# A change to a kernel

A Trainium2 kernel in raw Bass. Each change is traced through the code before it is run; then its result is given, and at the end why.

## The inputs

From the reference program:

~~~python
D_MODEL = 1024
BATCH = 1
SEQ = 256
DEPTH = 1
D_MIX = 1024
HG_HEADS = 4
HG_KDIM = 128
HG_VDIM = 128
HG_WIDTH = HG_HEADS * HG_VDIM
HG_CHUNK = 64
SW_HEADS = 4
SW_HDIM = 64
SW_WIDTH = SW_HEADS * SW_HDIM
SW_PATTERNS = ((128, 1), (512, 4), (2048, 16))
SW_BLOCK = 128
RK_HEADS = 4
RK_HDIM = 64
RK_WIDTH = RK_HEADS * RK_HDIM
RK_DECAY_LORA = 64
RK_AAA_LORA = 64
RK_MV_LORA = 32
RK_GATE_LORA = 128
RK_GN_EPS = 64e-5
HG_IN = 4 * HG_WIDTH
SW_IN = 3 * SW_WIDTH
RK_IN = 3 * RK_WIDTH + RK_DECAY_LORA + RK_AAA_LORA + RK_GATE_LORA
N_IN = HG_IN + SW_IN + RK_IN
D_FF = 2816
CONV_W = 3
PLE_DIM = 256
NORM_EPS = 1e-6
MEM_LEN = 256
EPS = 1e-6
NEG_INF = -1e30
CONV_WIDTH = 512
CONV_KERNEL = 31
NSA_HEADS = 8
HEAD_DIM = 64
NSA_WIDTH = NSA_HEADS * HEAD_DIM
NSA_KV_GROUPS = 2
HEADS_PER_GROUP = NSA_HEADS // NSA_KV_GROUPS
KV_WIDTH = NSA_KV_GROUPS * HEAD_DIM
MIX_WIDTH = CONV_WIDTH + NSA_WIDTH
ROT_DIM = HEAD_DIM // 4
ROPE_THETA = 500000.0
CMP_BLOCK = 32
CMP_STRIDE = 16
def setup_inputs(seed=0):
    out = dict(first_inputs(seed))
    for name, value in second_inputs(seed + 1).items():
        if name != "x":
            out[name + "_2"] = value
    return out
def setup_inputs(seed=0):
    import zlib
    import numpy as np
    out = dict(_drawn_inputs(seed))
    spreads = {}
    factors = {'norm_mix_g': 3.71,
     'norm_ffn_g': 4.109,
     'norm_ple_g': 8.0,
     'final_norm_g': 2.787,
     'hgrn_gnorm_g': 7.196,
     'rwkv_w2': 8.0,
     'rwkv_a0': 4.623,
     'rwkv_a2': 5.119,
     'rwkv_k_k': 6.656,
     'rwkv_k_a': 4.307,
     'rwkv_ln_w': 8.0,
     'rwkv_ln_b': 8.0,
     'ffn_conv_b': 4.439,
     'mix_norm_g_2': 5.917,
     'conv_dw_b_2': 3.35,
     'conv_ln_g_2': 6.249,
     'conv_ln_b_2': 7.512,
     'cmp_pos_2': 8.0,
     'cmp_b1_2': 8.0,
     'cmp_b2_2': 8.0,
     'mem_q_norm_g_2': 8.0,
     'mem_kv_norm_g_2': 8.0,
     'peer_norm_g_2': 8.0,
     'peer_w_q_2': 4.173,
     'peer_sub_keys_2': 4.145,
     'peer_u_2': 4.582,
     'peer_v_2': 4.157,
     'final_norm_g_2': 2.823}
    for name, (base, spread) in spreads.items():
        noise = np.random.default_rng([zlib.crc32(name.encode()), seed]).standard_normal(out[name].shape)
        drawn = base * np.exp(spread * noise) if base else spread * noise
        out[name] = jnp.asarray(drawn.astype(out[name].dtype))
    for name, factor in factors.items():
        out[name] = (out[name] * factor).astype(out[name].dtype)
    return out
~~~

## The kernel

This version passes the check below. Parts that the changes do not touch are left out, as marked.

~~~python
import concourse.bass as bass
import numpy as np
from concourse import mybir
from contextlib import ExitStack
F32 = mybir.dt.float32
F32R = mybir.dt.float32r
BF16 = mybir.dt.bfloat16
I32 = mybir.dt.int32
U32 = mybir.dt.uint32
ALU = mybir.AluOpType
ACT = mybir.ActivationFunctionType
AX = mybir.AxisListType
P = 128
T = 256
TT = T // P
D = 1024
KD = D // P
CW = 512
UNIT = 1024
UNITS = 4
EPS = 1e-6
# ... lines 22 to 30 left out
CONV_K, CONV_T = 31, 4
CONV_PE = 20
NSA_H, NSA_G, NSA_D = 8, 2, 64
CMP_B, CMP_S = 32, 16
N_CMP = (T - CMP_B) // CMP_S + 1
ROPE_HALF = 8
ROPE_THETA = 500000.0
MEM_H = 4
PEER_H, PEER_K, PEER_TOP = 8, 128, 16
N_RET = PEER_H * PEER_TOP
LEVELS = 6
MASKS = LEVELS + 5
# ... lines 43 to 48 stand in the diff
                "rrmmmhhrrmmrrrddddhdrdhrrhddrhhrddhhhhddhhhddhdrhddhhhrrhhhhrhhhrdhhdhdddddhhhhddhdddhhddddrdrddddhd"
                "drhrdrdrdhdhrddddhrhrddddhddddrdrdddhrrrrhddrddhdrhrhhrhrdhddddddrddddhddddddddrddddddddrrdddddrdddd"
                "ddddddddddddrhm")
MEMORY_ORDER = ("dddnddddndddndndddddddaaddabbdddaabddabdddbaddbdaddaabeebbbedffeddddfddeddfddddddfedddfeeffddeeffddddddd"
                "dddddddddddddddddddddabef")
BY_HALVES = ((0, 0), (0, 1), (1, 0), (1, 1), (0, 2), (0, 3), (1, 2), (1, 3))
LAST_QUARTER_LAST = ((0, 0), (0, 1), (1, 0), (1, 1), (0, 2), (1, 2), (0, 3), (1, 3))
MIXERS_2_ORDER = ("nnddnddddddqnnddnddddnqddnddddddddddddddddddddddddkkcqqdddkdddddddddqdkkqdddddddddqtddkkkdddddcckqkd"
                  "dddkkdqkkkctkqkdddccqkckqdqkdtdtkkdctdqqttttttdcktktddtqdctttttctkdddtcddqqktkttdtdkqdcdddcqtttttkdq"
                  "ctdcqtttkcttkkcctcccqqddttckddcqkkqttttkccctctttqttqqcktttdtqttttttddddttdcttccccccccdktckdqddddddkc"
                  "qdqcccckccqdcddddccdkkckqttqcddddkddckccqqqkcckktqcqcq")
STREAM = {}
# ... lines 61 to 66 left out
N_CHUNKS = _at
def columns_plan():
    plan, at = {}, 0
    for name, n in (("norm_mix_g", 8), ("norm_ffn_g", 8), ("norm_ple_g", 8), ("rwkv_mu", 8), ("rwkv_w0", 2),
# ... lines 71 to 74 left out
                    ("peer_norm_g_2", 8), ("final_norm_g", 8), ("eps", 1), ("gn_eps", 1), ("one", 1)):
# ... lines 76 to 80 left out
def shape_constants():
# ... lines 82 to 84 left out
    first = []
# ... lines 86 to 89 left out
    first.append(np.eye(P))
    same = i[:, None] // RK_C == i[None] // RK_C
    first.append(same & (i[:, None] < i[None]))
    first.append(same & (i[:, None] <= i[None]))
    first.append(i[:, None] // RK_N == i[None] // RK_N)
    first.append(from_left_to_right(RK_C))
    first.append(np.broadcast_to(np.arange(D) % HG_C != 0, (P, D)))
# ... lines 97 to 102 left out
    first.append(np.stack([i < RK_N, i >= RK_N], 1))
# ... lines 104 to 107 left out
    second.append(np.broadcast_to(inv, (P, ROPE_HALF)))
    join = lambda parts: np.ascontiguousarray(np.concatenate([np.asarray(a, np.float32) for a in parts], 1))
    return join(always), join(first), join(second)
CONSTS = shape_constants()
class Lane:
# ... lines 113 to 117 left out
    def wait(self, *needs):
        for need in needs:
            if need is None or need[1] <= 0:
                continue
            sem, value = need
            if self.known.get(id(sem), 0) < value:
                self.known[id(sem)] = value
                self.steps.append(lambda e, sem=sem, value=value: e.wait_ge(sem, value))
    def do(self, f, *needs, own=None):
        self.wait(*needs)
        if self.chained if own is None else own:
            self.wait(self.now())
        self.n += 1
        self.last[self.strand] = self.n
        self.steps.append(lambda e: f(e).then_inc(self.sem, 1))
        return self.now()
    def quiet(self, f, *needs):
        self.wait(*needs)
        self.steps.append(f)
# ... lines 137 to 139 left out
class Banks:
    def __init__(self, pairs):
        self.pairs, self.free, self.strand = pairs, [()] * (2 * len(pairs)), "main"
        self.turn = {"main": 0}
        self.range = {"main": (4, 4)}
    def take(self, n=1):
        lo, count = self.range[self.strand]
        turn = self.turn[self.strand]
        if n == 2 and turn % 2:
            turn += 1
        at = lo + turn % count
        self.turn[self.strand] = turn + n
        needs = [x for b in range(at, at + n) for x in self.free[b]]
        return at, self.pairs[at // 2][:, at % 2 * 512:(at % 2 + n) * 512], needs
    def release(self, at, n, *tokens):
        for b in range(at, at + n):
            self.free[b] = tokens
def build(nc, stream, cols, rows, consts0, consts1, consts2, x, mem, positions, small_w, cmp_w1, cmp_w2, peer_keys, p_t, out):
    ctx = ExitStack()
    with ctx:
        def sb(name, shape, dt=F32):
            return ctx.enter_context(nc.sbuf_tensor(name, shape, dt))
        def sem(name):
            return ctx.enter_context(nc.semaphore(name))
        raw = [sb(f"raw{i}", [P, UNIT]) for i in range(UNITS)]
# ... lines 165 to 169 left out
        xn = sb("xn", [P, TT, D])
        col = sb("col", [P, N_COLS])
        row = sb("row", [P, D])
        ident_iota = sb("ident_iota", [P, 2 * P])
        picks = sb("picks", [P, 3, T])
        ss = sb("ss", [P, 40])
        ident, iota = ident_iota[:, 0:P], ident_iota[:, P:2 * P]
# ... lines 177 to 179 left out
        banks = Banks([ps_chunk[0][:, :], ps_chunk[1][:, :], misc[:, 0:1024], misc[:, 1024:2048]])
        s_w = [sem(f"s_w{i}") for i in range(UNITS)]
        s_hi1, s_hi = sem("s_hi1"), sem("s_hi")
        s_lo1, s_lo = sem("s_lo1"), sem("s_lo")
# ... lines 184 to 192 left out
        def c(name, i=0, n=1):
            return col[:, COLS[name][0] + i:COLS[name][0] + i + n]
        def r(plan, name):
            at, n = plan[name]
            return row[:, at:at + n]
        memory_of = ExitStack()
        places = {}
        def phase(name, *tensors):
            memory_of.close()
            for key, shape, dt in tensors:
                places[key] = memory_of.enter_context(nc.sbuf_tensor(f"{name}_{key}", shape, dt))
# ... lines 204 to 223 left out
        def mm(out, lhsT, rhs, start=True, stop=True):
            return lambda e: e.matmul(out, lhsT, rhs, start=start, stop=stop, skip_group_check=True)
        def interleave(until=None, **strands):
            live = [name for name in strands if name not in through]
            for name in live:
                if name not in rows_at:
                    banks.range[name], banks.turn[name], rows_at[name] = strands[name][:2], 0, 0
# ... lines 231 to 236 left out
            while live and until not in through:
                for name in list(live):
                    switch(name)
                    for _ in range(strands[name][3]):
                        if name in live and next(strands[name][2], "end") == "end":
                            live.remove(name)
                            through.append(name)
# ... lines 244 to 246 left out
        def weave(order, **strands):
            for name, (lo, n, _) in strands.items():
                banks.range[name], banks.turn[name], rows_at[name] = (lo, n), 0, 0
# ... lines 250 to 267 left out
                lane.strand = "main"
                lane.last["main"] = lane.n
        through = []
        rows_at = {"main": 0}
        def rows_from(base):
            moved, rows_at[banks.strand] = base != rows_at[banks.strand], base
            return pe.now() if moved else None
        sent = {}
        def load(name, dst, src, *needs):
            if name not in sent:
                sent[name] = [sem("s_load_" + name), 0]
            group = sent[name]
            group[1] += 16
# ... lines 281 to 293 stand in the diff
                    e.wait_ge(s_lo1, i * UNITS + (q + 1 - UNITS))
                    e.wait_ge(s_lo, i * UNITS + (q + 1 - UNITS))
                    put(q, i * UNITS + q)
        sp.wait(*have_x)
        sp.steps.append(feed)
        def over_chunks(lane, first, count, body):
            def run(e):
                n, end = first, first + count
                while n < end and (n == first or n % 2):
                    body(e, n % 2, n, n // 2)
                    n += 1
                pairs = (end - n) // 2
# ... lines 306 to 313 left out
            lane.steps.append(run)
        widths = {STREAM["w_in token"][0] + 2: RK_H * RK_N, STREAM["w_in_2 token"][0] + 1: 280}
        def split_hi(e, q, n, width=CW):
            e.wait_ge(s_w[q], n * 16 + 16)
            for part, used_up, made in ((0, s_use1, s_hi1), (1, s_use, s_hi)):
                if not isinstance(n, int) or UNITS * n + q >= 2:
                    e.wait_ge(used_up, n * UNITS + (q - 1))
                s = slice(part * CW, part * CW + width)
                e.activation(w_hi[q % 2][:, s], raw[q][:, s], ACT.Copy).then_inc(made, 1)
        def split_lo(e, q, n, parts=(0, 1), width=CW):
            for part, high, made in [((0, s_hi1, s_lo1), (1, s_hi, s_lo))[i] for i in parts]:
                e.wait_ge(high, n * UNITS + (q + 1))
                s = slice(part * CW, part * CW + width)
                e.tensor_tensor(w_lo[q % 2][:, s], raw[q][:, s], w_hi[q % 2][:, s].bitcast(F32),
                                ALU.subtract).then_inc(made, 1)
        halves_of_unit = ((0, s_lo1, s_use1), (1, s_lo, s_use))
        split_ahead = [1]
        def split_chunks(first, count, act_hooks=(), dve_hooks=(), more=0, ahead=2, act_lead={}, dve_lead={}):
            begin = split_ahead[0]
            split_ahead[0] = ahead
            for lane, split, hooks, lead in ((act, split_hi, act_hooks, act_lead), (dve, split_lo, dve_hooks, dve_lead)):
# ... lines 335 to 352 left out
                def run(e, body=body, split=split, hooks=hooks):
# ... lines 354 to 356 left out
                    if pairs > 2:
                        for _ in range(2):
# ... lines 359 to 377 left out
                lane.steps.append(run)
            chunk_at[0] = first + count
        def product3(e, o, stationary, moving, start, stop, low_x=None):
            for i, (a, b) in enumerate(((0, 0), (1, 0), (0, 1)) if low_x is None else ((0, 0), (0, 1), (1, 0))):
                if i == 2 and low_x is not None:
# ... lines 383 to 400 left out
        def multiply(name, token_major, by_k=(), between=None):
# ... lines 402 to 404 left out
            def first_two(e, slot, n):
# ... lines 406 to 412 left out
                for o, w in units:
                    for part, _, used_up in halves_of_unit:
# ... lines 415 to 465 left out
        def woven_split(u, second=True):
# ... lines 467 to 470 left out
            act.quiet(lambda e: split_hi(e, u % UNITS, u // UNITS, width))
            pool.quiet(lambda e: split_lo(e, u % UNITS, u // UNITS, (0,), width))
            if second:
                dve.quiet(lambda e: split_lo(e, u % UNITS, u // UNITS, (1,), width))
        def woven_products(u, n, q, part, some, token_major, ps, left, x_made=None, tile_end=False):
            width = widths.get(n, CW)
            w = (w_hi[u % 2], w_lo[u % 2])
            _, made, used_up = halves_of_unit[part]
# ... lines 479 to 501 left out
            pe.quiet(run)
        def woven_first_two(u, ps, left, by_k, i):
# ... lines 504 to 517 left out
            pe.quiet(high if i < 4 else low)
        def woven_first_halves(u, ps, left, by_k, i):
# ... lines 520 to 537 left out
            pe.quiet((high((0,), (0, 1, 2, 3)), high((1,), (0, 1, 2, 3)), high((0, 1), (4, 5)), high((0, 1), (6, 7)),
                      low(0, 0), low(0, 1), low(1, 0), low(1, 1))[i])
        def dense(first, count, token_major, evac, *needs, by_k=(), pairs=1, func=lambda n: ACT.Copy, midway=None,
# ... lines 541 to 547 left out
            def evacuate(u):
                n, q = divmod(u, UNITS)
                width = widths.get(n, CW)
                for b in ((0, 1) if token_major and q == UNITS - 1 else (q // 2,) if not token_major and q % 2 else ()):
                    s = slice(b * CW, b * CW + width)
# ... lines 553 to 565 left out
                    if scale is None:
                        act.quiet(run)
                    elif token_major:
                        act.quiet(lambda e, run=run, b=b: run(e, scale=scale[0](b)), *scale[1])
                    else:
                        dve.quiet(by_token, *scale[1])
                        if func(n) != ACT.Copy:
                            scaled_at[0] += 1
                            act.quiet(in_place)
# ... lines 575 to 593 left out
            for u in units:
# ... lines 595 to 603 left out
                while scale is not None and u % UNITS == UNITS - 1 and not scale[1]:
# ... lines 605 to 634 left out
        PART, BIAS, ROOT, INV = 0, 4, 6, 8
        diagonal = picks[:, 0, :].rearrange("p (t n) -> p t n", t=TT)
        s_part, s_sum = sem("s_part"), sem("s_sum_h")
        parts_made, sums_made = [0], [0]
        def square(t, cols, at, *needs):
            return act.do(lambda e: e.activation(xn[:, t, cols], h[:, t, cols], ACT.Square, accum_out=ss[:, at:at + 1]),
                          *needs, own=False)
        def prepare_root():
            act.quiet(lambda e: e.activation(ss[:, 15:16], c("one"), ACT.Sqrt))
        def inverse_root(squared, bias, *needs, scale=1.0 / D):
            made = []
            for t in range(TT):
                root = act.do(lambda e, t=t: e.activation(ss[:, ROOT + t:ROOT + t + 1], ss[:, 2 + t:3 + t], ACT.Sqrt,
                                                          scale=scale, bias=bias(t)), squared[t](), *needs, own=False)
                dve.do(lambda e, t=t: e.reciprocal(ss[:, INV + t:INV + t + 1], ss[:, ROOT + t:ROOT + t + 1]), root)
                made.append(dve.do(lambda e, t=t: e.tensor_scalar(diagonal[:, t, :], ident, ss[:, INV + t:INV + t + 1],
                                                                  None, ALU.mult)))
            return made
        def keep_warm(n):
            at, ps, free = banks.take()
            pe.wait(*free)
            for _ in range(n):
                pe.quiet(mm(ps[:, 0:P], ident, ident))
            banks.release(at, 1)
        half_bias = lambda t: ss[:, BIAS + t:BIAS + t + 1]
        def scaled_x(src, gain, diagonals):
            taken = [banks.take() for _ in range(KD // 2)]
            place = lambda k: (2 * (k // 4) + k % 2, k // 2 % 2)
            turned = [None] * KD
            for k0 in (0, 4):
                for t in range(TT):
                    for k in (k0, k0 + 2, k0 + 1, k0 + 3):
                        b, i = place(k)
                        _, ps, free = taken[b]
                        turned[b] = pe.do(mm(ps[:, (2 * i + t) * P:(2 * i + t + 1) * P], src[:, t, k * P:(k + 1) * P],
                                             diagonal[:, t, :]), diagonals[t], *free)
            by_k = []
            for k in range(KD):
                b, i = place(k)
                by_k += into_x(taken[b][1][:, i * T:(i + 1) * T], k, gain, [turned[b]] + [by_k[k - 2][1] for _ in range(i)])
                if i:
                    banks.release(taken[b][0], 1, by_k[k][1])
            return by_k
        class HalfOfX:
            def __init__(self, src, k0, gain):
                self.src, self.k0, self.gain = src, k0, gain
                kept, banks.strand = banks.strand, "main"
                self.taken = [banks.take() for _ in range(2)]
                banks.strand = kept
                self.high, self.low, self.turned = {}, {}, {}
            def place(self, k):
                b, i = (k - self.k0) % 2, (k - self.k0) // 2
                return b, self.taken[b][1][:, i * T:(i + 1) * T]
            def tiles(self):
                return [self.k0 + i for i in range(4)]
            def turn(self, *ready):
                for t in range(TT):
                    for k in (self.k0, self.k0 + 2, self.k0 + 1, self.k0 + 3):
                        b, o = self.place(k)
                        self.turned[b] = pe.do(lambda e, k=k, t=t, o=o: e.transpose(
                            o[:, t * P:(t + 1) * P], self.src[:, t, k * P:(k + 1) * P], ident),
                            ready[t], *self.taken[b][2])
            def turned_by(self, s_done, s_ready):
                free = [need for b in range(2) for need in self.taken[b][2]]
                def between(e):
                    for sem, value in free:
                        e.wait_ge(sem, value)
                    for t in range(TT):
                        e.wait_ge(s_ready[t], 1)
                        for k in (self.k0, self.k0 + 2, self.k0 + 1, self.k0 + 3):
                            b, o = self.place(k)
                            last = e.transpose(o[:, t * P:(t + 1) * P], self.src[:, t, k * P:(k + 1) * P], ident)
                    last.then_inc(s_done, 1)
                self.turned = {b: (s_done, 1) for b in range(2)}
                return between
            def highs(self):
                for k in self.tiles():
                    b, o = self.place(k)
                    self.high[k] = act.do(lambda e, k=k, o=o: e.activation(x_hi[:, k, :], o, ACT.Copy, scale=self.gain(k)),
                                          self.turned[b], own=False)
            def lows(self, *some):
                for k in some or self.tiles():
                    b, o = self.place(k)
                    self.low[k] = dve.do(lambda e, k=k, o=o: e.scalar_tensor_tensor(
                        out=x_lo[:, k, :], in0=o, scalar=self.gain(k), in1=x_hi[:, k, :].bitcast(F32),
                        op0=ALU.mult, op1=ALU.subtract), self.high[self.k0 + 2 + b], own=False)
                    if k >= self.k0 + 2:
                        banks.release(self.taken[b][0], 1, self.low[k])
# ... lines 723 to 728 left out
        def squares_of_tile(t, at, *needs, scratch=None):
            return act.do(lambda e: e.activation(xn[:, t, :] if scratch is None else scratch, h[:, t, :], ACT.Square,
                                                 accum_out=ss[:, at + t:at + t + 1]), *needs, own=False)
        def turn(srcs, needs, evac, rows_out=P, banks_n=1):
            at, ps, free = banks.take(banks_n)
            for i, s in enumerate(srcs):
                done = pe.do(lambda e, i=i, s=s: e.transpose(ps[0:rows_out, i * P:(i + 1) * P], s, ident),
                             *needs, *free)
            tokens = evac(ps[0:rows_out, 0:len(srcs) * P], done)
            banks.release(at, banks_n, *tokens)
            return tokens
        def into_x(src, k, gain, needs):
            pieces = [src[:, i * T:(i + 1) * T] for i in range(src.shape[1] // T)]
            high = [act.do(lambda e, i=i, piece=piece: e.activation(x_hi[:, k + i, :], piece, ACT.Copy, scale=gain(k + i)),
                           *needs, own=False) for i, piece in enumerate(pieces)]
            return [(high[i], dve.do(lambda e, i=i, piece=piece: e.scalar_tensor_tensor(
                out=x_lo[:, k + i, :], in0=piece, scalar=gain(k + i), in1=x_hi[:, k + i, :].bitcast(F32),
                op0=ALU.mult, op1=ALU.subtract), high[-1], own=False)) for i, piece in enumerate(pieces)]
        def feature_major(src, gain, needs, k0=0, tiles=KD):
            by_k = []
            for b in range(tiles // 2):
                pieces = [src[:, t, k * P:(k + 1) * P] for k in (2 * b, 2 * b + 1) for t in range(TT)]
                def evac(ps, done, b=b):
                    by_k.extend(into_x(ps, k0 + 2 * b, gain, [done]))
                    return (by_k[-1][1],)
                turn(pieces, needs, evac)
            return by_k
        def copy_evac(lane, dst):
            def evac(ps, done):
                if lane is act:
# ... lines 759 to 761 left out
        def softmax_from_psum(products, heads, length, scale, gate, weights, needs, stats):
            n = -(-heads * length // 512)
            at, ps, free = banks.take(n)
# ... lines 765 to 768 left out
            dve.do(lambda e: e.tensor_reduce(top, s, AX.X, ALU.max), done)
            v = dve.do(lambda e: e.tensor_scalar(top, top, scale, -1.0, ALU.mult, ALU.mult))
            yield
            for hd in range(heads):
                a = act.do(lambda e, hd=hd: e.activation(weights[:, hd, :], s[:, hd, :], ACT.Exp, bias=top[:, hd:hd + 1],
                                                         scale=scale, accum_out=den[:, hd:hd + 1]), v, own=False)
            banks.release(at, n, a)
            yield
            v = dve.do(lambda e: e.reciprocal(den, den), a)
            if gate is not None:
# ... lines 779 to 781 left out
        def softmax(products, heads, length, scale, add, mult, gate, weights, needs, stats):
            n = -(-heads * length // 512)
            at, ps, free = banks.take(n)
# ... lines 785 to 790 left out
            banks.release(at, n, read)
            top, den = stats[:, 0:heads], stats[:, heads:2 * heads]
            wide = lambda a: a.unsqueeze(2).broadcast_to([P, heads, length])
            v = dve.do(lambda e: e.tensor_reduce(top, weights, AX.X, ALU.max))
# ... lines 795 to 799 left out
            if mult is not None:
                dve.do(lambda e: e.tensor_tensor(weights, weights,
                                                 mult.unsqueeze(1).broadcast_to([P, heads, length]), ALU.mult))
            dve.do(lambda e: e.tensor_reduce(den, weights, AX.X, ALU.add))
            dve.do(lambda e: e.reciprocal(den, den))
            if gate is not None:
                dve.do(lambda e: e.tensor_tensor(den, den, gate, ALU.mult))
            return dve.do(lambda e: e.tensor_tensor(weights, weights, wide(den), ALU.mult))
        def add_projection(name, by_k=()):
            first, count = multiply(name, True, by_k)
            tile = tiles_made[0]
            parts, sums = parts_made[0], sums_made[0]
            parts_made[0], sums_made[0] = parts + TT, sums + TT
            def add(e, slot, m):
# ... lines 814 to 818 left out
                e.wait_ge(s_part, parts + TT)
                e.tensor_scalar(ss[:, BIAS:BIAS + TT], ss[:, PART:PART + TT], 1.0 / D, EPS, ALU.mult, ALU.add)
# ... lines 821 to 826 left out
            def first_squares(e, slot, m):
                if m == first:
                    e.wait_ge(s_ev, first + 1)
                    for t in range(TT):
                        e.activation(xn[:, t, 0:CW], h[:, t, 0:CW], ACT.Square,
                                     accum_out=ss[:, PART + t:PART + t + 1]).then_inc(s_part, 1)
                    e.activation(ss[:, 15:16], c("one"), ACT.Sqrt)
            split_chunks(first, count, act_hooks=(None, first_squares), dve_hooks=(add,), ahead=1)
            return [(s_sum, sums + t + 1) for t in range(TT)]
        def woven_projection(name, order, x_parts, needs, gain=None, turn_at=(0, 0)):
            first, _ = STREAM[name]
# ... lines 838 to 840 left out
            parts, sums = parts_made[0], sums_made[0]
            parts_made[0], sums_made[0] = parts + (TT if gain is None else 0), sums + TT
# ... lines 843 to 846 left out
            def first_squares(e):
                e.wait_ge(s_ev, first + 1)
                for t in range(TT):
                    e.activation(xn[:, t, 0:CW], h[:, t, 0:CW], ACT.Square,
                                 accum_out=ss[:, PART + t:PART + t + 1]).then_inc(s_part, 1)
            def second_half(e):
                if gain is None:
                    e.wait_ge(s_part, parts + TT)
                    e.tensor_scalar(ss[:, BIAS:BIAS + TT], ss[:, PART:PART + TT], 1.0 / D, EPS, ALU.mult, ALU.add)
                for t in range(TT):
# ... lines 857 to 859 left out
                    if gain is not None and t == 0:
                        split_lo(e, 0, first + 2, (1,))
                e.wait_ge(s_sum, sums + TT)
                e.sem_inc(s_ev, 1)
            for i, (chunk, q) in enumerate(order):
# ... lines 865 to 867 left out
                for part, some in ((0, 0), (1, 0), (0, 1), (1, 1)) if last else ((0, 0), (0, 1), (1, 0), (1, 1)):
# ... lines 869 to 877 left out
                    if (part, some) == (0, 0):
                        if i == end_0:
                            dve.wait(*needs)
                            dve.quiet(first_half)
                        woven_split(u + 1, not last)
                        if i == end_0 and gain is None:
                            act.quiet(first_squares)
                        if last and gain is None:
                            prepare_root()
                    if last and (part, some) == turn_at and gain is not None:
                        ends_of[name] = [(lane.sem, lane.n) for lane in work]
                        half = HalfOfX(h, 0, gain)
                        half.turn((s_ev, first + 1), (s_ev, first + 1))
# ... lines 891 to 894 left out
            dve.quiet(second_half)
            if gain is None:
                dve.quiet(lambda e: split_lo(e, 0, first + 2, (1,)))
# ... lines 898 to 900 left out
        def part_of_x(src, first_q, count, t, x_parts):
# ... lines 902 to 906 left out
            made_x = turn([src[:, t, k * P:(k + 1) * P] for k in range(2 * count)], [dve.now()], evac)
# ... lines 908 to 917 left out
        def split_second():
            if split_ahead[0] == 1:
                dve.wait((s_lo1, UNITS * chunk_at[0] + 1))
                for lane, split in ((act, split_hi), (dve, split_lo)):
                    lane.quiet(lambda e, split=split, n=chunk_at[0]: split(e, 1, n))
                split_ahead[0] = 2
        def second_unit():
            assert split_ahead[0] == 1
            n, split_ahead[0] = chunk_at[0], 2
            def second_low():
                dve.wait((s_lo1, UNITS * n + 1))
                dve.quiet(lambda e: split_lo(e, 1, n))
            return lambda: act.quiet(lambda e: split_hi(e, 1, n)), second_low
        def normed_x(gain, added, *bias_made, warm=6):
            keep_warm(warm)
            squared = [lambda t=t: square(t, slice(CW, D), 2 + t, added[t]) for t in range(TT)]
            diagonals = inverse_root(squared, half_bias, *bias_made)
            split_second()
            return scaled_x(h, gain, diagonals)
        Z = cut(8, 1024)
        k1 = cut(consts1.shape[1])
        masks = k1[:, 0:MASKS * P].rearrange("p (m n) -> p m n", m=MASKS)
        strict, inclusive, head_ones = masks[:, 7, :], masks[:, 8, :], masks[:, 9, :]
        restart = k1[:, MASKS * P:MASKS * P + D]
        sw_held = k1[:, MASKS * P + D:MASKS * P + D + 512].rearrange("p (t n) -> p t n", t=TT)
        sw_add = k1[:, MASKS * P + D + 512:MASKS * P + D + 1024].rearrange("p (t n) -> p t n", t=TT)
# ... lines 944 to 961 stand in the diff
        turned_last = turned[-1]
        zc = Z[:, 0:2, :].rearrange("p c (k t) -> p (c k) t", t=T)
        zq, zf = Z[:, 2, :], Z[:, 3, :]
        zb = Z[:, 4, :].rearrange("p (k t) -> p k t", t=T)
        zi, zg = (Z[:, n, :].rearrange("p (t n) -> p t n", t=TT) for n in (5, 6))
        zv = Z[:, 7, :].rearrange("p (t n) -> p t n", t=TT)
        base = used[0]
        def hgrn():
            K, LF, B, KL = cut(D), cut(D), cut(D), cut(D)
            S = cut(8, P)
            EL = cut(16)
            E, QL = zf, LF
            QE = QL
            KT, O = (a.rearrange("p (t n) -> p t n", t=TT) for a in (K, E))
# ... lines 976 to 980 left out
            a = act.do(lambda e: e.activation(LF, LF, ACT.Ln, bias=c("one")))
# ... lines 982 to 988 left out
            for level in range(-1, LEVELS):
# ... lines 990 to 1009 left out
                at, ps, free = banks.take(2)
                for i in range(8):
                    lo = i * P
                    done = pe.do(mm(ps[:, lo:lo + P], k_l[:, lo:lo + P], q_l[:, lo:lo + P]), v, act.now(), *free)
# ... lines 1014 to 1017 left out
                banks.release(at, 2, v)
# ... lines 1019 to 1030 left out
            for t in range(TT):
                turn([KL[:, hd * T + t * P:hd * T + (t + 1) * P] for hd in range(HG_H)], [v],
                     copy_evac(act, KT[:, t, :]))
            yield from evacuated(6, pe)
            for t in range(TT):
                yield
                at, ps, free = banks.take()
                for hd in range(HG_H):
                    done = pe.do(mm(ps[:, hd * P:(hd + 1) * P], S[:, 2 * hd + t, :], zi[:, t, hd * P:(hd + 1) * P]),
# ... lines 1040 to 1042 left out
                banks.release(at, 1, a)
            dve.do(lambda e: e.memset(state, 0.0))
            for n in range(T // HG_C):
                t, lo = n // 2, HG_C * (n % 2)
                if n:
                    yield
                    at, ps, free = banks.take()
                    for hd in range(HG_H):
                        done = pe.do(mm(ps[lo:lo + HG_C, hd * P:(hd + 1) * P],
# ... lines 1052 to 1056 left out
                    banks.release(at, 1, v)
                if n < T // HG_C - 1:
                    yield
                    at, ps, free = banks.take()
                    for hd in range(HG_H):
                        done = pe.do(mm(ps[:, hd * P:(hd + 1) * P], KT[lo:lo + HG_C, t, hd * P:(hd + 1) * P],
# ... lines 1063 to 1069 left out
                    banks.release(at, 1, v)
# ... lines 1071 to 1076 left out
            v = dve.do(lambda e: e.tensor_reduce(EL[:, 0:8], KL.rearrange("p (a b) -> p a b", b=P), AX.X, ALU.add))
            yield
            a = act.do(lambda e: e.activation(EL[:, 8:16], EL[:, 0:8], ACT.Sqrt, scale=1.0 / P, bias=c("eps")), v)
            dve.do(lambda e: e.reciprocal(EL[:, 0:8], EL[:, 8:16]), a)
# ... lines 1081 to 1085 left out
        def windows():
# ... lines 1087 to 1095 left out
            for t in range(TT):
                length = (t + 1) * P
                def products(ps, needs, t=t, length=length):
                    for hd in (0, 2, 1, 3):
                        j, lo = hd // 2, SW_D * (hd % 2)
                        done = pe.do(mm(ps[:, hd * length:(hd + 1) * length], zb[lo:lo + SW_D, j, t * P:(t + 1) * P],
# ... lines 1102 to 1106 left out
                for k in range(t + 1):
                    turn([w[:, hd, k * P:(k + 1) * P] for hd in range(SW_H)], [v], copy_evac(act, PT[:, k, :]))
                yield
                at, ps, free = banks.take()
                for hd in range(SW_H):
                    for k in range(t + 1):
                        done = pe.do(mm(ps[:, hd * SW_D:(hd + 1) * SW_D], PT[:, k, hd * P:(hd + 1) * P],
# ... lines 1114 to 1116 left out
                banks.release(at, 1, v)
        def rwkv():
            two = lambda: cut(512)
            A, LW, B, KK, PX, AB, KB, R, K2, X1, X2, X3 = (two() for _ in range(12))
            G = cut(TT, T)
            S0 = cut(2, P)
            U, RH = picks[:, 2, :], cut(T)
            EL, BS = cut(8), cut(8)
            MT, NT, RAT, RKT, Y1, ML = (cut(8, P) for _ in range(6))
# ... lines 1126 to 1130 left out
            place = lambda hd, t: (hd % 2) * 4 + (hd // 2) * 2 + t
# ... lines 1132 to 1149 left out
            at, ps, free = banks.take(2)
            for j in range(2):
                pe.do(mm(ps[:, j * T:(j + 1) * T], wa[0:64, j * P:(j + 1) * P], th[0:64, :]), a, *free)
            for j in range(2):
                done = pe.do(mm(ps[:, 512 + j * T:512 + (j + 1) * T], wa[64:128, j * P:(j + 1) * P], CM[64:128, 6, :]))
            for j in range(2):
                act.do(lambda e, j=j, ps=ps: e.activation(LW[:, j * T:(j + 1) * T], ps[:, j * T:(j + 1) * T], ACT.Sigmoid,
                                                   bias=c("rwkv_w0", j)), done)
                yield
                a = act.do(lambda e, j=j, ps=ps: e.activation(A[:, j * T:(j + 1) * T], ps[:, 512 + j * T:512 + (j + 1) * T],
                                                       ACT.Sigmoid, bias=c("rwkv_a0", j)))
            banks.release(at, 2, a)
            gate_at, gps, free = banks.take()
            for t in range(TT):
                gdone = pe.do(mm(gps[:, t * T:(t + 1) * T], sg[:, t * P:(t + 1) * P], g2), *free)
            g_tok = act.do(lambda e: e.activation(flat(G), gps, ACT.Copy), gdone)
            banks.release(gate_at, 1, g_tok)
# ... lines 1167 to 1169 left out
            in_front = slice(0, RK_C // 2)
# ... lines 1171 to 1177 left out
            for j in range(2):
                s = slice(j * T, (j + 1) * T)
# ... lines 1180 to 1183 left out
            at, ps, free = banks.take()
            done = pe.do(mm(ps, head_ones, X2), v, *free)
            yield
            a = act.do(lambda e, ps=ps: e.activation(X2, ps, ACT.Sqrt), done)
            banks.release(at, 1, a)
            dve.do(lambda e: e.tensor_scalar(X2, X2, 1e-12, None, ALU.max), a)
            dve.do(lambda e: e.reciprocal(X2, X2))
            dve.do(lambda e: e.tensor_tensor(KK, KK, X2, ALU.mult))
            for j in range(2):
                s = slice(j * T, (j + 1) * T)
# ... lines 1194 to 1209 left out
            for src, dst in ((flat(vv), VT), (AB, ABT), (KB, KBT)):
                turn([src[:, j * T + t * P:j * T + (t + 1) * P] for t in range(TT) for j in range(2)], [v],
                     copy_evac(act, flat(dst)))
            turned = act.now()
            for j in range(2):
                s = slice(j * T, (j + 1) * T)
# ... lines 1216 to 1219 left out
            at, ps, free = banks.take()
            for t in range(TT):
                for j in range(2):
                    lo = t * 4 + 2 * j
                    done = pe.do(mm(ps[:, lo:lo + 2], X2[:, j * T + t * P:j * T + (t + 1) * P], head_pick), v, *free)
            yield
            v = dve.do(lambda e, ps=ps: e.tensor_copy(BS, ps[:, 0:8]), done)
            banks.release(at, 1, v)
            first_chunks_read.extend([v, pe.now()])
            for dst, left, right, mask in ((MT, AB, PX, strict), (NT, KB, PX, strict), (RAT, AB, R, inclusive),
                                           (RKT, KB, R, inclusive)):
                yield
                at, ps, free = banks.take(2)
                for hd in range(RK_H):
                    j, lo = hd // 2, RK_N * (hd % 2)
                    for t in range(TT):
                        s = slice(j * T + t * P, j * T + (t + 1) * P)
                        i = place(hd, t)
                        done = pe.do(mm(ps[:, i * P:(i + 1) * P], left[lo:lo + RK_N, s], right[lo:lo + RK_N, s]), *free)
# ... lines 1239 to 1242 left out
                banks.release(at, 2, v)
            eye4 = ident.unsqueeze(1).broadcast_to([P, 4, P])
            halves = [slice(0, 4), slice(4, 8)]
# ... lines 1246 to 1250 left out
            for half in halves:
                at, ps, free = banks.take()
                for i in range(4):
                    done = pe.do(mm(ps[:, i * P:(i + 1) * P], ML[:, half, :][:, i, :], ident), masked, *free)
# ... lines 1255 to 1257 left out
                banks.release(at, 1, v)
# ... lines 1259 to 1262 left out
            for level in range(1, LEVELS + 1):
                yield
                copied = []
                for h2, half in enumerate(halves):
                    at, ps, free = banks.take()
                    for i in range(4):
                        done = pe.do(mm(ps[:, i * P:(i + 1) * P], ML[:, half, :][:, i, :], MX[:, half, :][:, i, :]),
                                     masked, updated[h2], *free)
                    copied.append(act.do(lambda e, ps=ps, half=half: e.activation(flat(Y1[:, half, :]), ps, ACT.Copy),
# ... lines 1272 to 1384 left out
        kv = nc.dram_tensor("memory_kv", [4, P, UNIT], F32, kind="Internal").ap()
        s_kv = [sem(f"s_kv{slot}") for slot in range(2)]
        tokens_turned, first_chunks_read = [], []
        def dense_chunks():
# ... lines 1389 to 1399 left out
            for first, token_major in ((k_first, False), (v_first, True)):
                for n in (first, first + 1):
                    act.wait(*first_chunks_read, *[(s_kv[n % 2], 16)] * (n > k_first + 1))
                    yield from dense(n, 1, token_major, lambda n: Z[:, n % 2, :], *tokens_turned)
                    act.quiet(lambda e, n=n: e.dma_start(kv[n - k_first], Z[:, n % 2, :]).then_inc(s_kv[n % 2], 16),
# ... lines 1405 to 1430 left out
        for lane in work:
# ... lines 1432 to 1509 left out
        def ffn_down(GT_hi, GT_lo, s_gl, first, count, into_p):
# ... lines 1511 to 1543 left out
            dve.quiet(lambda e: e.sem_inc(s_ev, count), sums[1][-1])
# ... lines 1545 to 1548 left out
        def ple_and_norm(added):
# ... lines 1550 to 1575 left out
            def own_root(e):
                e.wait_ge(s_own_square, TT)
                e.activation(over_root, ss[:, 2:4], ACT.Sqrt, scale=1.0 / D, bias=c("eps")).then_inc(s_own_root, 1)
            def own_inverse(e):
                e.wait_ge(s_own_root, 1)
                e.reciprocal(inverse, over_root).then_inc(s_inverse, 1)
# ... lines 1582 to 1601 left out
            def first_gains(e, slot, m):
                if m == first:
                    cols = halves[0]
                    for t in range(TT):
                        e.wait_ge(s_ple_sum[t], 1)
                        e.tensor_tensor(xn[:, t, cols], h[:, t, cols], row[:, cols], ALU.mult).then_inc(s_gain, 1)
# ... lines 1608 to 1641 left out
            act.quiet(lambda e: e.sem_inc(s_ev, 1), gate_made[1])
# ... lines 1643 to 1651 left out
        def own_norm(*turned):
            act.wait(*turned)
            dve.wait(*turned)
            at = ss[:, 16:18]
            sums = dve.do(lambda e: e.tensor_tensor(at, at, ss[:, PART:PART + TT], ALU.add))
            root = act.do(lambda e: e.activation(at, at, ACT.Sqrt, scale=1.0 / D, bias=c("eps")), sums)
# ... lines 1658 to 1661 left out
        def mixers_2():
            other_x = HalfOfX(h, 4, both_gains)
            t = BothHalves(next_x, other_x)
            inverse, over_root, bias = ss[:, 38:40], ss[:, 6:8], ss[:, 4:6]
# ... lines 1666 to 1684 left out
            def norm():
# ... lines 1686 to 1704 left out
                for t in range(TT):
                    root = act.do(lambda e, t=t: e.activation(over_root[:, t:t + 1], ss[:, 2 + t:3 + t], ACT.Sqrt,
# ... lines 1707 to 1745 left out
        def conv_module(Z2, first, x_parts):
            pad = CONV_K - 1
            U = cut(CONV_T, T + pad)
# ... lines 1749 to 1751 left out
            diagonals = [cut(2, half, side), cut(2, half, side)]
# ... lines 1753 to 1801 left out
            def taps_by_dve():
                for j in range(CONV_PE, CONV_K):
                    for k in range(CONV_T):
# ... lines 1805 to 1807 left out
                        tap, src = taps[:, k, j:j + 1], U[:, k, j:j + T]
# ... lines 1809 to 1812 left out
                        else:
                            sums = dve.do(lambda e, k=k, tap=tap, src=src: e.scalar_tensor_tensor(
# ... lines 1815 to 1822 left out
            def layer_norm(ready):
# ... lines 1824 to 1842 left out
                for b in range(2):
                    def evac(ps, done, b=b):
                        for i in range(2):
                            k = 2 * b + i
                            last = act.do(lambda e, k=k, i=i: e.activation(
                                SF[:, k * T:(k + 1) * T], ps[:, i * T:(i + 1) * T], ACT.Silu, scale=c("conv_ln_g_2", k),
                                bias=c("conv_ln_b_2", k)), done, own=False)
# ... lines 1850 to 1856 left out
        def nsa(Z2, first, causal, seen, seen_add, inv, pos_raw, cmpw1, cmpw2, begin, x_parts):
# ... lines 1858 to 1936 left out
            def keys():
# ... lines 1938 to 1940 left out
                X = spare[:, 2048:3008].rearrange("p (a m n) -> p a m n", a=2, m=16)
# ... lines 1942 to 1981 left out
                for kv in range(2):
                    a = act.do(lambda e, kv=kv, ps=ps: e.activation(
                        HD[:, kv * 30:kv * 30 + 30], ps[:, kv * 30:kv * 30 + 30], ACT.Gelu_apprx_tanh,
                        bias=c("cmp_b1_2", kv)), done)
# ... lines 1986 to 2262 left out
        early = nc.dram_tensor("early_rows", [EARLY, P, T], F32, kind="Internal").ap()
# ... lines 2264 to 2268 left out
        def u_products(e, b, w, u, tiles, part):
            _, made, used_up = halves_of_unit[part]
# ... lines 2271 to 2290 left out
        def fetch(e, q, c=0):
            i = c * 4 + q
            src = early[i, :, :] if isinstance(i, int) else early[bass.ds(i, 1), :, :].rearrange("a p n -> p (a n)")
            e.dma_start(gel[(q + 2) % 4], src).then_inc(s_back[q % 4], 16)
# ... lines 2295 to 2327 left out
        def peer_gates():
# ... lines 2329 to 2381 left out
            def tensor_gates(e):
                def row(c, q, part):
# ... lines 2384 to 2391 left out
            def activation_gates(e):
                def row(c, q, part):
# ... lines 2394 to 2408 left out
        def peer_experts():
# ... lines 2410 to 2522 left out
            gain, hg = xn[:, 0, :], [raw[2 + t][:, :] for t in range(TT)]
            halves = [slice(0, CW), slice(CW, D)]
            dve.wait(have_gain, *[(s_w[2 + t], 16 * (first + count)) for t in range(TT)])
            act.wait((s_own, P))
            squared = []
            for half, done in ((0, s_use1), (1, s_use)):
                dve.wait((done, u0 + 2 * rest + 2))
                added = [dve.do(lambda e, t=t, half=half: e.tensor_tensor(
# ... lines 2531 to 2549 left out
            for t in range(TT):
                sp_out[0] += 16
                act.quiet(lambda e, t=t: e.dma_start(out[t * P:(t + 1) * P, :], hg[t]).then_inc(s_out, 16), scaled[t])
# ... lines 2553 to 2555 left out
        for lane in work:
# ... lines 2557 to 2564 left out
        with nc.Block() as block:
            @block.sync
            def _(e):
                sp.emit(e)
            @block.tensor
            def _(e):
                pe.emit(e)
            @block.vector
            def _(e):
                dve.emit(e)
            @block.scalar
            def _(e):
                act.emit(e)
            @block.gpsimd
            def _(e):
# ... lines 2580 to 2589 left out
def lay_out(a):
# ... lines 2591 to 2593 left out
    parts = {}
# ... lines 2595 to 2610 left out
    stream = np.zeros((UNITS * N_CHUNKS, P, UNIT), np.float32)
    for name, (first, count) in STREAM.items():
# ... lines 2613 to 2624 left out
        at, n = COLS[name]
        cols[:, at:at + n] = value
    tiles = lambda v: v.reshape(-1, P).T
    for name, (at, n) in COLS.items():
# ... lines 2629 to 2640 left out
    for name, (at, n) in ROWS_1.items():
# ... lines 2642 to 2666 left out
~~~

## The check

Each version is built for the chip and then run in the instruction-level simulator with its race detector on. The run must end, and the outputs must be finite and agree with the reference within bounds. A version can fail by a data race, a semaphore race, a deadlock, NaN or inf, wrong values, a read of memory that it has not written, or a refusal by the build. The simulator fills memory that was never written with NaN and refuses most reads of bytes that still belong to an earlier tile.

## Change 1, to the kernel above

~~~diff
--- before.py
+++ after.py
@@ -43,6 +43,7 @@
 EARLY_SELECT, EARLY_GATES = 36, 32
 EARLY = EARLY_SELECT + EARLY_GATES
 EXP_AT = 20
+WARM = 12
 SUMS = ((0, 1, 16, 0), (1, 1, 8, 16), (2, 2, 8, 24), (4, 4, 4, 40), (8, 8, 1, 56))
 MIXERS_ORDER = ("ddddddddddddddddddddddddddmmddddddddddddrrrddddddrrrddmrddddmrdddddrddddddrrdddddddddhhdrdrhdrddhrrd"
                 "dhddhdrdhmdhdddddrhdhhdrhrrhddrddddhdrhhrdddhhdddrdhddhdddhrrdhdddhrhdddhhddhdhddrddrhddhhdrdddrhhdr"
@@ -281,13 +282,14 @@
             act.quiet(lambda e: e.dma_start(dst, src).then_inc(group[0], 16), *needs)
             return tuple(group)
         have_x = [load(f"x{t}", h[:, t, :], x[t * P:(t + 1) * P, :]) for t in range(TT)]
-        load("first", ident_iota[:, :], consts0)
+        have_ident = load("ident", ident_iota[:, :], consts0)
+        act.quiet(lambda e: e.dma_start(raw[0][:, :], stream[0, :, :]).then_inc(s_w[0], 16))
         have_first = load("first", col[:, :], cols)
         def feed(e):
             def put(q, u):
                 src = stream[u, :, :] if isinstance(u, int) else stream[bass.ds(u, 1), :, :].rearrange("a p n -> p (a n)")
                 e.dma_start(raw[q][:, :], src).then_inc(s_w[q], 16)
-            for q in range(UNITS):
+            for q in range(1, UNITS):
                 put(q, q)
             with e.Fori(1, chunk_at[0]) as i:
                 for q in range(UNITS):
@@ -944,18 +946,37 @@
         head_pick = k1[:, MASKS * P + D + 1024:MASKS * P + D + 1026]
         mixed = xn
         lora = cut(2 * T)
-        dve.wait(have_first)
-        act.wait(have_first)
-        pe.wait(have_first)
-        keep_warm(18)
-        prepare_root()
-        squared = [lambda t=t: square(t, slice(0, D), 2 + t, have_x[t]) for t in range(TT)]
-        diagonals = inverse_root(squared, lambda t: c("eps"))
-        pe.wait(*have_x)
-        for lane, parts in ((act, None), (pool, (0,)), (dve, (1,))):
-            for q in range(2):
-                lane.quiet((lambda e, q=q: split_hi(e, q, 0)) if parts is None else
-                           (lambda e, q=q, parts=parts: split_lo(e, q, 0, parts)))
+        first_eps = ss[:, 14:15]
+        ones = row[:, 0:CW // 2].bitcast(BF16)
+        dve.do(lambda e: e.memset(first_eps, EPS))
+        filled = dve.do(lambda e: e.memset(row[:, 0:CW // 2], 1.0))
+        at, warm_bank, _ = banks.take()
+        for _ in range(WARM):
+            warmed = pe.do(mm(warm_bank[:, 0:CW], ones[:, 0:P], ones), filled)
+        banks.release(at, 1)
+        act.quiet(lambda e: e.activation(ss[:, 15:16], first_eps, ACT.Sqrt), filled)
+        def square_first(t):
+            if t == 0:
+                return square(t, slice(0, D), 2, have_x[t])
+            dve.do(lambda e: e.tensor_tensor(xn[:, t, :], h[:, t, :], h[:, t, :], ALU.mult), have_x[t])
+            return dve.do(lambda e: e.tensor_reduce(ss[:, 2 + t:3 + t], xn[:, t, :], AX.X, ALU.add))
+        halves_of_weights = ((act, None), (pool, (0,)), (dve, (1,)))
+        def split_first(q):
+            for lane, parts in halves_of_weights:
+                lane.quiet((lambda e: split_hi(e, q, 0)) if parts is None else (lambda e: split_lo(e, q, 0, parts)))
+        diagonals = []
+        squared = [square_first(t) for t in (1, 0)][::-1]
+        for t in range(TT):
+            root = act.do(lambda e, t=t: e.activation(ss[:, ROOT + t:ROOT + t + 1], ss[:, 2 + t:3 + t], ACT.Sqrt,
+                                                      scale=1.0 / D, bias=first_eps), squared[t], own=t == 0)
+            dve.do(lambda e, t=t: e.reciprocal(ss[:, INV + t:INV + t + 1], ss[:, ROOT + t:ROOT + t + 1]), root)
+            diagonals.append(dve.do(lambda e, t=t: e.tensor_scalar(diagonal[:, t, :], ident, ss[:, INV + t:INV + t + 1],
+                                                                   None, ALU.mult), have_ident))
+        for q in range(2):
+            split_first(q)
+        pe.wait(have_ident, *have_x)
+        for lane in (act, dve):
+            lane.wait(have_first)
         split_up_to[0] = 2
         turned = scaled_x(h, lambda k: c("norm_mix_g", k), diagonals)
         have_tokens = load("memory", h[:, :, :], mem.rearrange("(t p) n -> p t n", p=P), pe.now())
~~~

### Trace

Step 1. The hunks in order.
- Hunk 1 adds the constant `WARM = 12`.
- Hunk 2 gives `ident_iota` its own load group "ident" and leaves `col` alone in "first". Weight unit 0 (`raw[0]`, `s_w[0]`) is now loaded from the ACT queue, and `feed` starts with `range(1, UNITS)`.
- Hunk 3 replaces the opening. DVE memsets write `ss[:, 14:15]` and `row[:, 0:256]`, and 12 bf16 warm matmuls run in one bank. The square of token tile 1 moves to DVE, the inverse root is written inline, and `split_first(q)` replaces the loop that queued the splits of units 0 and 1. The waits of ACT and DVE on `have_first` move later, PE's is dropped, and `have_ident` is added on DVE and PE.

Step 2. Unit 0 on another queue. ACT issues `e.dma_start(raw[0][:, :], stream[0, :, :]).then_inc(s_w[0], 16)`, while SP's `feed` puts units 1, 2 and 3. In the loop at i=1, q=0, SP waits for `s_lo1` and `s_lo` to reach 4 + (0+1-4) = 1 before it puts unit 4 into `raw[0]`. Can both increments of `s_w[0]` be in flight at once? Unit 4's put needs `s_lo1 >= 1`, which needs a split of unit 0, and that in turn needs `s_w[0] >= 16`. The two DMAs are ordered by that chain. The Trainium skill says that DMAs in flight on one semaphore can fill each other's count, so this order matters, and it is present.

Step 3. Load groups. `load` adds 16 per call and returns the current total. "ident" returns 16, and "first" now returns 16 for `col` alone. Readers of `ident`: the diagonal `tensor_scalar` takes `have_ident`, and `pe.wait(have_ident, *have_x)` precedes `scaled_x`. Readers of `col`: the gains in `into_x` run on ACT and DVE, after `lane.wait(have_first)`. The early roots no longer use `c("eps")`; they use `first_eps`. No printed early read of `col` is left without a wait.

Step 4. Warm operands. `row[:, 0:CW // 2]` is 256 fp32 columns, which become 512 bf16 columns. An fp32 1.0 viewed as bf16 is the pair 0 and 1.0, so the data is finite. The stationary operand is 128 by 128 and the moving operand is 128 by 512. The output `warm_bank[:, 0:CW]` is 512 fp32, exactly one bank. Each matmul waits on `filled`, the second DVE memset. `banks.release(at, 1)` leaves no tokens. Main's range is (4, 4), so the warm-up takes bank 4, and `scaled_x` takes 5, 6, 7 and 4. The next writer of bank 4 is again PE, whose matmuls complete in program order by the skill's tensor page. There is no PSUM conflict here.

Step 5. Does a later load of `row` overtake the warm reads? The load of `row` is among left-out lines. ACT waits on transpose tokens from `scaled_x` before its first `into_x` copy, and those PE counts lie above all 12 warm matmuls. A load that ACT issues after that is therefore safe; one placed elsewhere cannot be judged from the print.

Step 6. The squares. `[square_first(t) for t in (1, 0)][::-1]` issues t=1 on DVE and then t=0 on ACT; the reversal gives `squared[0]` as an ACT token and `squared[1]` as a DVE token. DVE writes `xn[:, 1, :]` and then reduces it. The reduce has no explicit need, so it relies on `self.chained`; that DVE is chained is suggested by neighbours such as the reciprocal and the following `tensor_scalar`, though the constructor is left out. Root 0 waits on ACT's own token, and root 1 on DVE's. `first_eps` is memset before `filled`, and ACT has waited on `filled`. No cycle appears: DVE waits only for x1 and then the roots, and ACT waits for `filled`, x0 and the DVE reduce.

Step 7. The queued splits. The new lines are:
`for lane, parts in halves_of_weights:`
`lane.quiet((lambda e: split_hi(e, q, 0)) if parts is None else (lambda e: split_lo(e, q, 0, parts)))`.
`quiet` does `self.steps.append(f)`, so the lambda's body runs only at emission inside the Block, long after the loop. Which `parts` does it then see? The removed lines bound `q=q, parts=parts` as defaults; the new lambdas bind nothing. `q` is a parameter of each `split_first` call, so it is 0 in one call and 1 in the other. `parts` is one local of that call, rebound by the loop to `None`, `(0,)` and `(1,)`. When the steps are emitted it holds `(1,)`.

The conditional itself is evaluated during the loop, so ACT correctly gets `split_hi`. Pool's lambda, queued with `(0,)`, emits `split_lo(e, 0, 0, (1,))`. DVE's emits the same.

Step 8. Follow unit 0. In `split_lo`, index 1 gives part 1, high `s_hi`, made `s_lo`. Pool waits for `s_hi >= 1` and then writes `w_lo[0][:, 512:1024]` with `.then_inc(s_lo, 1)`. DVE waits for `s_hi >= 1` and writes the same `w_lo[0][:, 512:1024]` with `.then_inc(s_lo, 1)`. Neither waits on the other, since the only shared gate is ACT's `s_hi`. Two engines write the same SBUF bytes with no order between them. The equal values do not supply an order. Unit 1 repeats it on `w_lo[1]`, with `s_hi >= 2`.

Step 9. Further effects. `w_lo[0][:, 0:512]` is written by nobody for unit 0, and `s_lo1` gets no increment from units 0 and 1. SP's first loop trip waits on `s_lo1 >= 1`. Any PE product over the low part of the first half is gated by `s_lo1` through `halves_of_unit`; the exact wait is in left-out lines. ACT's split of unit 2, part 0, waits for `s_use1 >= 1`, which comes from those products. With nothing else to raise `s_lo1`, the stream would stall. `s_lo` would also reach 2 on unit 0 alone, from unordered increments, so a wait on it could be met early.

Step 10. Ranking. The double write occurs as soon as ACT finishes the second half of unit 0, on every schedule. The stall on `s_lo1` appears afterwards, when PE and SP reach their waits, and a wait on `s_lo` comes later still, if at all. With the race detector on, the unordered Pool and DVE writes to `w_lo[0][:, 512:1024]` should be reported first; a hang is the next most likely report.

Verdict before the run: it fails with a data race (chance of passing: 4 in 100).

### Result

The version failed with a data race.

~~~text
RaceCondition: Single-core race (core 0)
WRITE(w_lo0) without proper synchronization with prior op WRITE(w_lo0) which is DVE instruction #9, but this WRITE is only synchronized with DVE instructions through #4.
Prior Instruction I-6835 : DVE TensorTensor wait:S[s_hi]>=1 out=[dt.float32r@w_lo0_set+512:[[1024, 128], [1, 512]]] in=[dt.float32@raw0_set+512:[[1024, 128], [1, 512]], dt.float32@w_hi0_set+512:[[1024, 128], [1, 512]]] op=AluOpType.subtract  update:S[s_lo]++1
Current Instruction I-12039 :  PL TensorTensor wait:S[s_hi]>=1 out=[dt.float32r@w_lo0_set+512:[[1024, 128], [1, 512]]] in=[dt.float32@raw0_set+512:[[1024, 128], [1, 512]], dt.float32@w_hi0_set+512:[[1024, 128], [1, 512]]] op=AluOpType.subtract  update:S[s_lo]++1
~~~

## Trying a fix

Steps 7 and 8 found this fault: both lambdas read `parts` as `(1,)` at emission, so DVE instruction #9 and the Pool TensorTensor write `w_lo0` from column 512 after `s_hi` reaches 1. A repair must bind `parts` when each lambda is made.

~~~diff
--- before.py
+++ after.py
@@ -964,5 +964,6 @@
         def split_first(q):
             for lane, parts in halves_of_weights:
-                lane.quiet((lambda e: split_hi(e, q, 0)) if parts is None else (lambda e: split_lo(e, q, 0, parts)))
+                lane.quiet((lambda e: split_hi(e, q, 0)) if parts is None else
+                           (lambda e, parts=parts: split_lo(e, q, 0, parts)))
         diagonals = []
         squared = [square_first(t) for t in (1, 0)][::-1]
~~~

With `parts` bound per lambda, Pool emits part 0 with `s_lo1` and DVE part 1 with `s_lo`, as the removed lines did; `q` is already fixed by each call. The race and the missing `s_lo1` increments both go. What remains open is whatever the early stop hid: the load of `row` against the warm reads, the untouched `known` waits, and the two queues that now raise `s_w[0]`. The printed order covers most of these. Chance of passing: 82 in 100.

The patched version passed the check.

The pass confirms that binding `parts` per lambda removes the unordered write, and that no stall or second fault follows in the simulator; the patched version was not run on a chip. It cures the fault, adds no wait and gives up no part of the change. The load of `row` that the forecast names stands in left-out lines, so the printed order does not settle it. No hunk was tested alone.

## Why change 1 failed

The rule, from the Trainium skill's overview: engines run in parallel and only semaphores order them, so writes by two engines to the same bytes need a wait between them. Before the change the defaults `q=q, parts=parts` gave Pool and DVE separate halves, so none was needed.

A chip would be harmed too (not run). Both writers compute the same difference, but `w_lo[0][:, 0:512]` is left unwritten and `feed` waits on `s_lo1`; a stall is likely.

The trace in hindsight. Steps 7 and 8 decided it. Step 6's "only for x1 and then the roots" omits DVE's wait on `have_ident`, a load that ACT queues before the squares, so no cycle follows from it. Steps 5, 6 and 9 rested partly on left-out lines: the load of `row`, the `Lane` constructor and the products' waits. The pass supports 5 and 6 in the simulator, since the warm-up and the tile-1 square remain in the patched version. Step 9's stall and early `s_lo` count were not reached; the patched version has neither cause, as its Pool split raises `s_lo1` and only DVE raises `s_lo` for units 0 and 1.

To carry over. When a change rewrites deferred lambdas made in a loop and drops default arguments such as `parts=parts`, check which value each lambda reads when it is finally called, and whether two engines then emit the same write.
